# A change to a kernel

A Trainium2 kernel in Tile. Each change is traced through the code before it is run; then its result is given, and at the end why.

## The inputs

From the reference program:

~~~python
D_MODEL = 1024
BATCH = 1
SEQ = 256
DEPTH = 2
N_SUB = 3
HALF_STEP = 0.5
D_FF = 2816
CONV_WIDTH = 4
EPS = 1e-6
LRU_WIDTH = D_MODEL
LRU_HEADS = 8
LRU_BLOCK = LRU_WIDTH // LRU_HEADS
LRU_C = 8.0
SSD_WIDTH = D_MODEL
SSD_HEADDIM = 64
SSD_HEADS = SSD_WIDTH // SSD_HEADDIM
SSD_GROUPS = 2
SSD_STATE = 128
SSD_CHUNK = 128
SSD_CONV_DIM = SSD_WIDTH + 2 * SSD_GROUPS * SSD_STATE
HYB_SPLITS = (LRU_WIDTH, 2 * LRU_WIDTH, 2 * LRU_WIDTH + SSD_WIDTH, 2 * LRU_WIDTH + SSD_WIDTH + SSD_CONV_DIM)
HYB_IN = HYB_SPLITS[-1] + SSD_HEADS
HYB_OUT = LRU_WIDTH + SSD_WIDTH
MLSTM_WIDTH = 2 * D_MODEL
MLSTM_HEADS = 4
MLSTM_HEADDIM = MLSTM_WIDTH // MLSTM_HEADS
MLSTM_QKV_BLOCK = 4
MLSTM_CHUNK = 64
N_EVEN = (DEPTH + 1) // 2
N_ODD = DEPTH // 2
kernel_name = 'hybrid_rglru_ssd_mlstm_macaron_adaln'
~~~

The reference program's inputs, by name, type and shape:

~~~text
x: float32 [1, 256, 1024]
c: float32 [1, 1024]
ada_w: float32 [2, 1024, 9216]
ada_b: float32 [2, 9216]
norm_g: float32 [2, 3, 1024]
ffn_w_gate: float32 [2, 2, 1024, 2816]
ffn_w_up: float32 [2, 2, 1024, 2816]
ffn_w_down: float32 [2, 2, 2816, 1024]
hyb_w_in: float32 [1, 1024, 4624]
hyb_w_out: float32 [1, 2048, 1024]
lru_conv_w: float32 [1, 4, 1024]
lru_conv_b: float32 [1, 1024]
lru_wa: float32 [1, 8, 128, 128]
lru_ba: float32 [1, 1024]
lru_wx: float32 [1, 8, 128, 128]
lru_bx: float32 [1, 1024]
lru_lambda: float32 [1, 1024]
ssd_conv_w: float32 [1, 4, 1536]
ssd_conv_b: float32 [1, 1536]
ssd_dt_bias: float32 [1, 16]
ssd_a_log: float32 [1, 16]
ssd_d: float32 [1, 16]
ssd_norm_g: float32 [1, 1024]
mlstm_w_up: float32 [1, 1024, 4096]
mlstm_conv_w: float32 [1, 4, 2048]
mlstm_conv_b: float32 [1, 2048]
mlstm_wq: float32 [1, 512, 4, 4]
mlstm_wk: float32 [1, 512, 4, 4]
mlstm_wv: float32 [1, 512, 4, 4]
mlstm_w_gates: float32 [1, 6144, 8]
mlstm_b_gates: float32 [1, 8]
mlstm_norm_g: float32 [1, 2048]
mlstm_skip: float32 [1, 2048]
mlstm_w_down: float32 [1, 2048, 1024]
final_norm_g: float32 [1024]
~~~

## The kernel

This version passes the check below. Parts that the changes do not touch are left out, as marked.

~~~python
import math
from contextlib import ExitStack
import numpy as np
import concourse.bass as bass
import concourse.tile as tile
from concourse import mybir
from concourse._compat import with_exitstack
from concourse.masks import make_identity
F32 = mybir.dt.float32
F32R = mybir.dt.float32r
I32 = mybir.dt.int32
AF = mybir.ActivationFunctionType
ALU = mybir.AluOpType
AX = mybir.AxisListType
NOSYNC = mybir.DependencyInfo(mybir.DependencyClass.NoSync, mybir.DependencyReason.DATA)
P = 128
T = 256
D = 1024
ND = D // P
FF = 2816
NF = FF // P
EPS = 1e-6
BIG = 1e30
COLS = [
    ("ada_b", 6 * 24), ("norm_g", 6 * 8),
    ("lru_cw", 32), ("lru_cb", 8), ("lru_ba", 8), ("lru_bx", 8), ("lru_lam", 8),
    ("ssd_cw", 48), ("ssd_cb", 12), ("ssd_d", 8), ("ssd_g", 8),
    ("ml_cw", 64), ("ml_cb", 16), ("ml_g", 16), ("ml_skip", 16), ("fin_g", 8),
]
COL = {}
_o = 0
for _n, _w in COLS:
    COL[_n] = _o
    _o += _w
NCOL = _o
NF0 = 8
LRU_LAG = 2
VLAG, SLAG = 2, 2
BEGIN_ORDER = [(i, k) for k in range(6) for i in range(4)] + [(i, k) for i in range(4) for k in (6, 7)]
AHEAD = [0, 0, 0, 0, 0, 0]
FFN_TILES = NF * 16 + ND * NF
HYB_TILES = 36 * 8 + 16 + ND * 16
ML_TILES = 32 * 8 + ND * 16
SUB_TILES = [FFN_TILES, HYB_TILES, FFN_TILES, FFN_TILES, ML_TILES, FFN_TILES]
NTILE = sum(SUB_TILES)
PIECE = 8
PLACES = (("wloc", 192), ("whic", 320), ("wloa", 320), ("whia", 448), ("wlob", 448), ("whib", 64))
FIRST_PLACE = 64
LO_ROW = 384
ADA_PLAN = [
    (0, (17, 43), range(16, 40)), (0, (43, 65), range(48, 64)), (1, (26, 45), range(40, 48)),
    (2, (6, 60), range(64, 96)), (3, (6, 60), range(96, 136)), (5, (6, 40), range(136, 144)),
]
class Weights:
    LEAD = 4
    def __init__(self, tc, src, raw_pool, part_pool, pump):
        self.tc, self.nc, self.src, self.pump = tc, tc.nc, src, pump
        self.raw_pool, self.part_pool = raw_pool, part_pool
        self.pos = 0
        self.made = 0
        self.ahead = 0
        self.parts = {}
        self.splits = {}
        self.after = {}
    def _piece(self, i):
        nc = self.nc
        w = PIECE * P
        raw = self.raw_pool.tile([P, w], F32, tag="wraw", name=f"wraw{i}")
        nc.sync.dma_start(raw, self.src[i])
        hi, lo = (self.part_pool.tile([P, w], F32R, tag=f"{n}{'abc'[i % 3]}", name=f"{n}{i}") for n in ("whi", "wlo"))
        with self.tc.high_priority(offset=self.ahead):
            if i < 2:
                raw_hi = nc.scalar.copy(hi, raw)
                if i == 1:
                    self.tc.add_manual_dep(raw_hi.ins, self.first[1].ins.name, NOSYNC, reason="the first input first")
            else:
                raw_hi = nc.scalar.copy(hi, raw)
            self.last = nc.vector.tensor_tensor(out=lo, in0=raw, in1=hi.bitcast(F32), op=ALU.subtract)
        if i < 2:
            self.tc.add_manual_dep(self.last.ins, self.first[0].ins.name, NOSYNC, reason="the first input first")
        self.parts[i] = (hi, lo)
        self.splits[i] = (raw_hi, self.last)
        for n, ins in self.after.pop(i, ()):
            self._behind(i, n, ins)
    def _behind(self, i, n, ins):
        self.tc.add_manual_dep(self.splits[i][n].ins, ins.ins.name, NOSYNC, reason="the norm first")
    def behind(self, i, n, ins):
        if i in self.splits:
            self._behind(i, n, ins)
        else:
            self.after.setdefault(i, []).append((n, ins))
    def next(self):
        i, k = divmod(self.pos, PIECE)
        if k == 0:
            while self.made <= min(i + (self.LEAD if i >= 2 * NF0 - 3 else 1), NTILE // PIECE - 1):
                self._piece(self.made)
                self.made += 1
            self.parts.pop(i - 1, None)
            self.pump(i)
        self.pos += 1
        hi, lo = self.parts[i]
        return hi[:, k * P:(k + 1) * P], lo[:, k * P:(k + 1) * P]
@with_exitstack
def body(ctx: ExitStack, tc: tile.TileContext, a, out, dbg=None):
    nc = tc.nc
    PS = bass.MemoryType.PSUM
    cst = ctx.enter_context(tc.tile_pool(name="cst", bufs=1))
    xp = ctx.enter_context(tc.tile_pool(name="xp", bufs=1))
    rawp = ctx.enter_context(tc.tile_pool(name="rawp", bufs=4))
    partp = ctx.enter_context(tc.tile_pool(name="partp", bufs=2))
    at = FIRST_PLACE
    for tag, place in PLACES:
        if (place - at) % 512:
            partp.tile([P, (place - at) % 512 // 4], F32, name=f"pad_{tag}", bufs=1)
        partp.tile([P, PIECE * P], F32R, tag=tag, name=f"place_{tag}")
        at = place
    adap = ctx.enter_context(tc.tile_pool(name="adap", bufs=3))
    modp = ctx.enter_context(tc.tile_pool(name="modp", bufs=5))
    small = ctx.enter_context(tc.tile_pool(name="small", bufs=4))
    tmp = ctx.enter_context(tc.tile_pool(name="tmp", bufs=2))
    tmp.tile([P, 96], F32, name="tpad", bufs=1)
    ps_mm = ctx.enter_context(tc.tile_pool(name="ps_mm", bufs=4, space=PS))
    ps_ax = ctx.enter_context(tc.tile_pool(name="ps_ax", bufs=1, space=PS))
    def mm_bank(name):
        return ps_mm.tile([P, 512], F32, tag="mm", name=name)
    def ax_bank(name, tag="ax"):
        return ps_ax.tile([P, 512], F32, tag=tag, name=name, bufs=2 if tag == "ax" else 1)
    def any_bank(name, tag):
        return mm_bank(name) if tag == "mm" else ax_bank(name, tag)
    first = ExitStack()
    fpool = first.enter_context(tc.tile_pool(name="first", bufs=1, reuse_waits="tile"))
    crow = fpool.tile([1, D], F32, name="crow")
    nc.scalar.dma_start(crow, a["c"])
    xn = fpool.tile([P, 2, D], F32, name="xn")
    nc.sync.dma_start(xn[:, 0], a["x"][0:P, :])
    nc.sync.dma_start(xn[:, 1], a["x"][P:T, :])
    xall = xp.tile([P, ND, T], F32, name="x")
    cols = cst.tile([P, NCOL], F32, name="cols")
    xs_t = [xall[:, k, :] for k in range(ND)]
    hb = xp.tile([P, ND, 2 * LO_ROW], F32R, name="hb")
    xp.tile([P, 16], F32, name="xpad")
    hh, hl = hb[:, :, 0:T + 2], hb[:, :, LO_ROW:LO_ROW + T + 2]
    h = [hb[:, k, 0:2 * LO_ROW].rearrange("p (i t) -> p i t", i=2)[:, :, 0:T] for k in range(ND)]
    hx = [(hh[:, k, :], hl[:, k, :]) for k in range(ND)]
    def col(name, i):
        return cols[:, COL[name] + i:COL[name] + i + 1]
    ident = cst.tile([P, P], F32, name="ident")
    make_identity(nc, ident)
    eps = cst.tile([P, 1], F32, name="eps")
    nc.gpsimd.memset(eps, EPS)
    ones = cst.tile([P, P], F32, name="ones")
    nc.gpsimd.memset(ones, 1.0)
    cact = cst.tile([P, D], F32, name="cact")
    for i in range(2):
        b = mm_bank(f"c{i}")
        nc.tensor.matmul(b, ones[0:1, :], crow[:, 512 * i:512 * i + 512], start=True, stop=True)
        nc.scalar.activation(cact[:, 512 * i:512 * i + 512], b, AF.Silu)
    ss_in = fpool.tile([P, 2], F32, name="ss_in")
    for b in range(2):
        q = fpool.tile([P, D], F32, name=f"xsq{b}")
        nc.vector.scalar_tensor_tensor(out=q, in0=xn[:, b], scalar=1.0, in1=xn[:, b], op0=ALU.mult, op1=ALU.mult,
                                       accum_out=ss_in[:, b:b + 1])
    for k in range(0, ND, 2):
        b = mm_bank(f"xT{k}")
        for i in range(4):
            nc.tensor.transpose(b[:, i * P:(i + 1) * P], xn[:, i % 2, (k + i // 2) * P:(k + i // 2 + 1) * P], ident)
        nc.scalar.copy(xall[:, k:k + 2, :], b.rearrange("p (k t) -> p k t", k=2))
    tri = cst.tile([P, P], F32, name="tri")
    nc.gpsimd.affine_select(out=tri, in_=ones, pattern=[[1, P]], compare_op=ALU.is_ge, fill=0.0,
                            base=0, channel_multiplier=-1)
    mods = {}
    ada_raw = {}
    ADA_ORDER = [m for k in range(8) for m in (k, 8 + k)] + list(range(16, 24))
    def ada_block(b):
        s, r = divmod(b, 24)
        if s not in mods:
            mods[s] = modp.tile([P, 24], F32, tag="mod", name=f"mod{s}")
        raw = adap.tile([P, D], F32, tag="ada", name=f"ada{b}")
        nc.sync.dma_start(raw, a["adaT"][b])
        m = ADA_ORDER[r]
        nc.vector.scalar_tensor_tensor(out=raw, in0=raw, scalar=1.0, in1=cact, op0=ALU.mult, op1=ALU.mult,
                                       accum_out=mods[s][:, m:m + 1])
    starts = [0]
    for n in SUB_TILES:
        starts.append(starts[-1] + n // PIECE)
    due = {}
    for s, (lo, hi), jobs in ADA_PLAN:
        for i, b in enumerate(jobs):
            due.setdefault(starts[s] + lo + (hi - lo) * i // len(jobs), []).append(b)
    def pump(i):
        for b in due.get(i, ()):
            with tc.issue_after(W.last.ins if hasattr(W.last, "ins") else W.last):
                ada_block(b)
    W = Weights(tc, a["wst"], rawp, partp, pump)
    shifts, scales = {}, {}
    def mod_shift_scale(s):
        sh = shifts[s] = modp.tile([P, 8], F32, tag="shift", name=f"shift{s}")
        sc = scales[s] = modp.tile([P, 8], F32, tag="scale", name=f"scale{s}")
        m = mods[s]
        o, g = COL["ada_b"] + 24 * s, COL["norm_g"] + 8 * s
        nc.vector.tensor_tensor(out=sh, in0=m[:, 0:8], in1=cols[:, o:o + 8], op=ALU.add)
        nc.vector.tensor_tensor(out=sc, in0=m[:, 8:16], in1=cols[:, o + 8:o + 16], op=ALU.add)
        nc.vector.scalar_tensor_tensor(out=sc, in0=sc, scalar=1.0, in1=cols[:, g:g + 8], op0=ALU.add, op1=ALU.mult)
        return sh, sc
    def mod_gate(s, f):
        m = mods[s]
        o = COL["ada_b"] + 24 * s + 16
        g = modp.tile([P, 8], F32, tag="gate", name=f"gate{s}")
        nc.vector.tensor_tensor(out=g, in0=m[:, 16:24], in1=cols[:, o:o + 8], op=ALU.add)
        nc.vector.tensor_scalar(out=g, in0=g, scalar1=1.0, scalar2=f, op0=ALU.add, op1=ALU.mult)
        return g
    rsqrt_ends = []
    def rsqrt_small(v, shape, nm):
        w = small.tile(shape, F32, tag="rs_w", name=f"rsw_{nm}")
        y = small.tile(shape, F32, tag="rs_y", name=f"rsy_{nm}")
        nc.vector.tensor_scalar(out=w.bitcast(I32), in0=v.bitcast(I32), scalar1=1, scalar2=None,
                                op0=ALU.arith_shift_right)
        nc.vector.tensor_scalar(out=y.bitcast(I32), in0=w.bitcast(I32), scalar1=-1.0, scalar2=float(0x5F3759DF),
                                op0=ALU.mult, op1=ALU.add)
        for _ in range(3):
            nc.vector.tensor_tensor(out=w, in0=y, in1=y, op=ALU.mult)
            nc.vector.scalar_tensor_tensor(out=w, in0=w, scalar=-0.5, in1=v, op0=ALU.mult, op1=ALU.mult)
            end = nc.vector.scalar_tensor_tensor(out=y, in0=w, scalar=1.5, in1=y, op0=ALU.add, op1=ALU.mult)
        rsqrt_ends.append(end)
        return y
    def sum_tokens(acc, nm, tag):
        if isinstance(acc, list):
            pt = any_bank(f"rst_{nm}", tag)
            head = None
            for i, q in enumerate(acc):
                for b in range(2):
                    m = nc.tensor.matmul(pt[:, b:b + 1], q[:, b * P:(b + 1) * P], ones[:, 0:1],
                                         start=(i == b == 0), stop=(i == len(acc) - 1), skip_group_check=True)
                    if head is None:
                        head = m
                    elif i == 0:
                        tc.add_manual_dep(m.ins, head.ins.name, NOSYNC, reason="one start per bank")
        else:
            pt = acc
        return pt
    def rs_tokens(acc, n, nm, tag="ax"):
        pt = sum_tokens(acc, nm, tag)
        v = small.tile([P, 2], F32, tag="rs_v", name=f"rsv_{nm}")
        nc.vector.tensor_scalar(out=v, in0=pt[:, 0:2], scalar1=1.0 / n, scalar2=EPS, op0=ALU.mult, op1=ALU.add)
        return rsqrt_small(v, [P, 2], nm)
    def rs_bcast(acc, n, nm, tag="ax"):
        y = rs_tokens(acc, n, nm, tag)
        pb = any_bank(f"rsb_{nm}", tag)
        for b in range(2):
            nc.tensor.matmul(pb[:, b * P:(b + 1) * P], y[:, b:b + 1].to_broadcast([P, P]), ident,
                             start=True, stop=True)
        return pb[:, 0:T]
    def add_square(acc, x, i, n, nm):
        if i == 0:
            return nc.scalar.activation(acc[0], x, AF.Square).ins
        q = tmp.tile([P, T], F32, tag="sq", name=f"sq_{nm}")
        square = nc.scalar.activation(q, x, AF.Square).ins
        if i == n - 1:
            acc.append(q)
        else:
            nc.vector.tensor_tensor(out=acc[0], in0=acc[0], in1=q, op=ALU.add)
        return square
    def split(src, both):
        hi = both[:, 0, :]
        nc.scalar.copy(hi, src)
        nc.vector.tensor_tensor(out=both[:, 1, :], in0=src, in1=hi.bitcast(F32), op=ALU.subtract)
        return both
    def multiply(dst, both, start, stop):
        wh, wl = W.next()
        m = nc.tensor.matmul(dst, wh, both[:, 0, :], start=start, stop=False, skip_group_check=True)
        nc.tensor.matmul(dst, wh, both[:, 1, :], start=False, stop=False, skip_group_check=True)
        nc.tensor.matmul(dst, wl, both[:, 0, :], start=False, stop=stop, skip_group_check=True)
        return m
    def project(dst, rhs):
        for k, both in enumerate(rhs):
            multiply(dst, both, k == 0, k == len(rhs) - 1)
    def modulate_chunk(s, k, rs):
        sh, sc = shifts[s], scales[s]
        t = tmp.tile([P, T], F32, tag="v", name=f"ht{s}_{k}")
        mul = nc.vector.scalar_tensor_tensor(out=t, in0=xs_t[k], scalar=sc[:, k:k + 1], in1=rs,
                                             op0=ALU.mult, op1=ALU.mult)
        hi = nc.scalar.activation(h[k][:, 0, :], t, AF.Identity, bias=sh[:, k:k + 1])
        lo = nc.vector.scalar_tensor_tensor(out=h[k][:, 1, :], in0=t, scalar=sh[:, k:k + 1],
                                            in1=h[k][:, 0, :].bitcast(F32), op0=ALU.add, op1=ALU.subtract)
        return mul, hi, lo
    def scale_shift_columns(s):
        sh, _ = mod_shift_scale(s)
        shb = sh.unsqueeze(2).to_broadcast([P, 8, 2])
        nc.vector.tensor_copy(hh[:, :, T:T + 2], shb)
        nc.vector.tensor_tensor(out=hl[:, :, T:T + 2], in0=shb, in1=hh[:, :, T:T + 2].bitcast(F32), op=ALU.subtract)
    def scale_chunk(s, k):
        sc = scales[s]
        nc.scalar.activation(h[k][:, 0, :], xs_t[k], AF.Copy, scale=sc[:, k:k + 1])
        nc.vector.scalar_tensor_tensor(out=h[k][:, 1, :], in0=xs_t[k], scalar=sc[:, k:k + 1],
                                       in1=h[k][:, 0, :].bitcast(F32), op0=ALU.mult, op1=ALU.subtract)
    def begin(s, acc, nm):
        rs = xp.tile([P, T], F32, tag="rs", name=f"rs{s}")
# ... lines 298 to 315 left out
    def finish(b, rs, dst, nm):
        nc.vector.tensor_tensor(out=dst, in0=b[:, 0:T], in1=rs, op=ALU.mult)
        c = small.tile([P, 1], F32, tag="shc", name=f"shc_{nm}")
        nc.vector.tensor_copy(c, b[:, T:T + 1])
        return c
    def out_project(s, rhs, half, beside=None):
        acc = [xp.tile([P, T], F32, tag=f"ssq{s % 2}", name=f"ssq{s}")]
        banks = []
        if isinstance(rhs, tuple):
            *early, rhs = rhs
            for n, part in enumerate(early):
                for d in range(ND):
# ... lines 328 to 333 left out
                    for k, both in enumerate(part):
                        m = multiply(dst, both, n == 0 and k == 0 and d % 2 == 0, False)
                        if n == 0 and k == 0:
                            if d % 2 == 0:
                                head = m
                            else:
                                tc.add_manual_dep(m.ins, head.ins.name, NOSYNC, reason="one start per bank")
        for d in range(ND):
# ... lines 342 to 357 left out
            elif d == 5:
                root = small.tile([P, 1], F32, tag="root", name="root", bufs=1)
# ... lines 360 to 364 left out
    def ffn(s, acc, fp, during=None):
        ps = [None] * NF
        def parts_of(j, g):
            ps[j] = split(g, fp.tile([P, 2, T], F32R, tag="ph", name=f"ph{s}_{j}"))
        def evacuate(j, b):
            g = tmp.tile([P, T], F32, tag="t", name=f"fg{s}_{j}", bufs=5)
            nc.scalar.activation(g, b[:, 0:T], AF.Silu)
            nc.vector.tensor_tensor(out=g, in0=g, in1=b[:, T:2 * T], op=ALU.mult)
            parts_of(j, g)
        if s == 0:
            done = NF0
            rs = xp.tile([P, T], F32, tag="rs", name="rs0")
# ... lines 377 to 384 left out
            b1 = modp.tile([P, 8], F32, tag="gate", name="b1")
            o, g = COL["ada_b"], COL["norm_g"]
            nc.vector.tensor_scalar(out=b1, in0=cols[:, o + 8:o + 16], scalar1=1.0, scalar2=None, op0=ALU.add)
            for n, t in (("shift", shifts), ("scale", scales)):
                t[0] = modp.tile([P, 8], F32, tag=n, name=f"{n}0")
            for k in range(ND):
# ... lines 391 to 398 left out
                for j in range(NF0):
                    for i in range(2):
# ... lines 401 to 404 left out
                        elif k == 0:
                            tc.add_manual_dep(m.ins, heads[j].ins.name, NOSYNC, reason="one start per bank")
# ... lines 407 to 411 left out
        else:
# ... lines 413 to 415 left out
            for j in range(2):
                g = tmp.tile([P, T], F32, tag="t", name=f"fg{s}_{j}", bufs=5)
                cg = finish(banks[2 * j], rs, g, f"g{s}_{j}")
                u = tmp.tile([P, T], F32, tag="t", name=f"fu{s}_{j}", bufs=5)
# ... lines 420 to 434 left out
    def conv(dst, src, cw, cb, i, n):
        nc.scalar.activation(dst, src, AF.Identity, bias=cb, scale=cw(3))
        for j in (2, 1, 0):
            o = 3 - j
            nc.vector.scalar_tensor_tensor(out=dst[:, o:], in0=src[:, :T - o], scalar=cw(j), in1=dst[:, o:],
                                           op0=ALU.mult, op1=ALU.add)
    def log1p_series(e, shape, nm):
        d = small.tile(shape, F32, tag="l1d", name=f"l1d_{nm}", bufs=2)
        nc.vector.tensor_scalar(out=d, in0=e, scalar1=2.0, scalar2=None, op0=ALU.add)
        nc.vector.reciprocal(d, d)
        sv = small.tile(shape, F32, tag="l1s", name=f"l1s_{nm}", bufs=2)
        nc.vector.tensor_tensor(out=sv, in0=e, in1=d, op=ALU.mult)
        z = small.tile(shape, F32, tag="l1z", name=f"l1z_{nm}", bufs=2)
# ... lines 448 to 453 left out
    def exp_neg_abs(x, shape, nm):
        e = small.tile(shape, F32, tag="ena", name=f"ena_{nm}", bufs=2)
        nc.vector.scalar_tensor_tensor(out=e, in0=x, scalar=-1.0, in1=x, op0=ALU.mult, op1=ALU.min)
        nc.scalar.activation(e, e, AF.Exp)
        return e
    def hybrid(s, acc, sp, wk):
        ssd = sp.tile([P, 4096], F32, tag="ssd", name="ssd")
# ... lines 461 to 463 left out
        xs = sp.tile([P, 8, T], F32, name="ssd_x")
        sz = sp.tile([P, 8, T], F32, tag="ssd_z", name="ssd_z")
        xl = sp.tile([P, 8, T], F32, name="lru_x")
        aq = sp.tile([P, 2, 8, T], F32, tag="lru_aq", name="lru_aq")
# ... lines 468 to 470 left out
        for i in range(4):
            t = tmp.tile([P, T], F32, tag="t", name=f"bct{i}", bufs=5)
            first.append((t, finish(banks[i], rs, t, f"bc{i}")))
        def xbc(dst, src, ch):
            conv(dst, src, lambda j: col("ssd_cw", 12 * j + ch), col("ssd_cb", ch), ch, 12)
            nc.scalar.activation(dst, dst, AF.Silu)
# ... lines 477 to 479 left out
        hv = sp.tile([P, 2, 16], F32, name="hv")
        nc.gpsimd.dma_start(hv.rearrange("p i h -> p (i h)"), a["ssd_hv"][0:1, :].to_broadcast([P, 32]))
        wdt = wk.tile([P, 8, 16], F32, tag="dg", name="wdt", bufs=2)
        nc.gpsimd.dma_start(wdt, a["wdt"])
        wdh = sp.tile([P, 8, 16], F32R, name="wdh")
        nc.scalar.copy(wdh, wdt)
        wdl = sp.tile([P, 8, 16], F32R, name="wdl")
# ... lines 487 to 493 left out
        dtt = tmp.tile([P, T], F32, tag="t", name="dtt", bufs=5)[0:16]
# ... lines 495 to 498 left out
        dt = sp.tile([P, 2, 16], F32, name="dt")
# ... lines 500 to 514 left out
        acs = sp.tile([P, 2, 16], F32, name="acs")
        nc.vector.tensor_copy(acs, b[:, 0:32].rearrange("p (c h) -> p c h", c=2))
        dec = sp.tile([P, 16], F32, name="dec")
# ... lines 518 to 522 left out
        stk = sp.tile([48, T], F32R, name="stk")
# ... lines 524 to 527 left out
        hc = sp.tile([P, 8], F32, name="hc")
        hb = sp.tile([P, 16], F32, name="hb")
        o = COL["lru_ba"]
        sel = sp.tile([48, 16], F32R, name="sel")
# ... lines 532 to 544 left out
        bnat = sp.tile([P, 2 * P], F32, name="bnat")
# ... lines 546 to 551 left out
        cb = sp.tile([P, 2, 2, P], F32, name="cbt")
# ... lines 553 to 555 left out
        def ssd_values(g):
# ... lines 557 to 564 left out
            xw = wk.tile([P, 512], F32, tag="mt", name=f"xw{g}", bufs=3)
# ... lines 566 to 572 left out
        def lru_gates(c, part):
# ... lines 574 to 577 left out
            ti = tmp.tile([P, T], F32, tag="u", name=f"thi{c}")
# ... lines 579 to 583 left out
            t = tmp.tile([P, T], F32, tag="v", name=f"a2_{c}")
# ... lines 585 to 588 left out
        for c in range(8 + LRU_LAG):
            if c < 8:
# ... lines 591 to 593 left out
                parts[c] = split(xl[:, c, :], wk.tile([P, 2, T], F32R, tag="xlb", name=f"xlb{c}", bufs=LRU_LAG + 1))
# ... lines 595 to 603 left out
        for m in range(8):
# ... lines 605 to 610 left out
            mt = wk.tile([P, 2, 2, P], F32, tag="mt", name=f"mt{m}", bufs=3)
# ... lines 612 to 617 left out
            ce = wk.tile([P, 2, P], F32, tag="ce", name=f"ce{m}", bufs=2)
# ... lines 619 to 624 left out
            dg = wk.tile([P, P], F32, tag="dg", name=f"dg{m}", bufs=2)
# ... lines 626 to 639 left out
            if m % 4 == 0:
                gacc = [sp.tile([P, T], F32, name=f"gacc{g}")]
# ... lines 642 to 651 left out
        ysb = sp.tile([P, 8, 2, T], F32R, tag="ssd", name="ysb")
        ys = [split(xs[:, m, :], ysb[:, m]) for m in range(8)]
        yl, last = [], []
        def lru(n, c):
# ... lines 656 to 667 left out
            else:
                if c == 0:
                    last.append(sp.tile([P, 8, 2, T], F32R, tag="lru_aq", name="ylb"))
# ... lines 671 to 676 left out
    def mlstm_weights(pp, pw):
        NC = 16
        wc = pp.tile([P, 3, NC, 4], F32, name="wqkv")
        nc.gpsimd.dma_start(wc, a["ml_w"])
        wkr = pw.tile([P, NC, 4, 4], F32, name="wkr")
        nc.gpsimd.dma_start(wkr, a["ml_wkr"])
        bg = pp.tile([P, 8], F32, name="bg")
        nc.gpsimd.dma_start(bg, a["ml_bg"][0:1, :].to_broadcast([P, 8]))
        wqk = pp.tile([P, NC, 4], F32, name="wqk")
        pr = pw.tile([P, NC, 4, 4], F32, name="wqk_pr")
# ... lines 687 to 689 left out
        for i in range(3):
            r = pw.tile([P, NC, 8, 4], F32, tag="wgr", name=f"wgr{i}")
            nc.gpsimd.dma_start(r, a["ml_wg"][i])
            nc.vector.tensor_tensor(out=r, in0=r, in1=wc[:, i].unsqueeze(2).to_broadcast([P, NC, 8, 4]), op=ALU.mult)
            g = pp.tile([P, NC, 8], F32, name=f"wg{i}")
# ... lines 695 to 699 left out
    def mlstm(s, acc, sp, wk, weights):
        NC = 16
        wc, wqk, wcg, wvg, bg = weights
        half = [sp.tile([P, 4224], F32, tag=f"half{i}", name=f"half{i}")[:, 0:2048 + 2056] for i in range(2)]
# ... lines 704 to 706 left out
        bmask = sp.tile([P, 32, 4], F32, name="bmask")
# ... lines 708 to 711 left out
        mb = sp.tile([P, T], F32, name="mb")
# ... lines 713 to 715 left out
        sel = sp.tile([36, 4], F32R, name="sel4")
        with tc.issue_after(W.normed.ins):
            nc.vector.tensor_tensor(out=sel, in0=ident[0:36, 0:4], in1=ident[0:36, 32:36], op=ALU.add)
        xc = sp.tile([P, NC, T], F32, name="xc")
# ... lines 720 to 722 left out
        gp = sp.tile([P, 2, 20, 8], F32, name="gparts")
        ssb = []
        def convolve(c):
            if c < 4:
                src = xm[c]
                nc.scalar.activation(src, src, AF.Identity, bias=first[c])
            else:
                b = mm_bank(f"up{c}")
                project(b[:, 0:T], h)
                src = b[:, 0:T]
                nc.scalar.copy(xm[c], src)
            conv(xc[:, c, :], src, lambda j: col("ml_cw", 16 * j + c), col("ml_cb", c), c, 16)
            nc.scalar.activation(xc[:, c, :], xc[:, c, :], AF.Silu)
        qps = {}
        def values(c):
            hd = c // 4
            ve = wk.tile([P, 136], F32, tag="ve", name=f"ve{c}", bufs=2)
# ... lines 740 to 749 left out
            we = wk.tile([P, P], F32, tag="we", name=f"we{c}", bufs=2)
# ... lines 751 to 755 left out
            if c % 4 == 0:
                qps[hd] = wk.tile([P, 4, 264], F32, tag="qp", name=f"qp{hd}", bufs=4)
# ... lines 758 to 760 left out
        def scores(hd):
# ... lines 762 to 768 left out
            t = sp.tile([P, 384], F32, name=f"ssb{hd}")
# ... lines 770 to 783 left out
        gs = sp.tile([P, 2, 8], F32, name="gsum")
        nc.vector.tensor_reduce(out=gs, in_=gp.rearrange("p b c g -> p b g c"), axis=AX.X, op=ALU.add)
        nc.vector.tensor_tensor(out=gs, in0=gs, in1=bg.unsqueeze(1).to_broadcast([P, 2, 8]), op=ALU.add)
        fx = sp.tile([P, 2, 4], F32, name="fx")
# ... lines 788 to 795 left out
        fc = sp.tile([P, 2, 4], F32, name="fcum")
        nc.vector.tensor_copy(fc, b[:, 0:8].rearrange("p (b h) -> p b h", b=2))
        en = sp.tile([P, 2, 4], F32, name="en")
# ... lines 799 to 802 left out
        er = tmp.tile([P, T], F32, tag="t", name="erow", bufs=5)[0:4]
        nc.vector.tensor_copy(er, b[0:4, 0:T])
        gm = tmp.tile([P, T], F32, tag="t", name="gmax", bufs=5)[0:4]
        nc.vector.tensor_tensor_scan(out=gm, data0=er, data1=er, initial=0.0, op0=ALU.max, op1=ALU.max)
        stk = sp.tile([36, T], F32R, name="stk4")
# ... lines 808 to 813 left out
        em = sp.tile([P, 2, 4], F32, name="em")
# ... lines 815 to 818 left out
        def attend(i):
            num = half[i][:, 0:2048].rearrange("p (h b n) -> p h b n", h=2, b=2)
            mv = sp.tile([P, 2, 2, 2], F32, name=f"mv{i}")
            den = sp.tile([P, 2, 2], F32, name=f"den{i}")
            for j in range(2):
# ... lines 824 to 826 left out
                w = wk.tile([P, 384], F32, tag="wt", name=f"wt{hd}", bufs=2)
# ... lines 828 to 834 left out
                for tb in range(2):
# ... lines 836 to 842 left out
                    stt = small.tile([P, 2, 6], F32, tag="bst", name=f"bst{hd}{tb}")
# ... lines 844 to 849 left out
            r = sp.tile([P, 2, 2], F32, name=f"mlr{i}")
# ... lines 851 to 853 left out
            v = small.tile([P, 2, 2], F32, tag="mlv", name=f"mlv{i}")
# ... lines 855 to 864 left out
        def merge(i):
            num = halves[i]
            for q in range(8):
                c = 8 * i + q
                b = ax_bank(f"hT{c}", ("p", "q")[c % 2])
                for tb in range(2):
                    nc.tensor.transpose(b[:, tb * P:(tb + 1) * P], num[:, q // 4, tb, q % 4 * P:(q % 4 + 1) * P], ident)
                nc.scalar.activation(xc[:, c, :], xc[:, c, :], AF.Copy, scale=col("ml_skip", c))
                nc.vector.scalar_tensor_tensor(out=xc[:, c, :], in0=b[:, 0:T], scalar=col("ml_g", c), in1=xc[:, c, :],
                                               op0=ALU.mult, op1=ALU.add)
# ... lines 875 to 878 left out
        for c in range(NC):
            if c % 8 == 0:
                yb.append(sp.tile([P, 8, 2, T], F32R, tag=f"half{c // 8}", name=f"yb{c // 8}"))
            b = mm_bank(f"zz{c}")
            project(b[:, 0:T], h)
            if c % 4 == 0:
                sz = wk.tile([P, 4, 264], F32, tag="qp", name=f"sz{c // 4}", bufs=4)
# ... lines 886 to 894 left out
    for s in range(6):
        W.ahead = AHEAD[s]
        kind = ("ffn", "hyb", "ffn", "ffn", "ml", "ffn")[s]
        if s == 3:
            pp = outer.enter_context(tc.tile_pool(name="mlp", bufs=1, reuse_waits="tile"))
        with ExitStack() as sc:
            if kind == "ffn":
                fp = sc.enter_context(tc.tile_pool(name=f"ffn{s}", bufs=NF, reuse_waits="tile"))
                fp.tile([P, 56 if s in (2, 5) else 48], F32, name=f"pad{s}", bufs=1)
                during = None
                if s == 3:
                    pw = sc.enter_context(tc.tile_pool(name="mlpw", bufs=1, reuse_waits="tile"))
# ... lines 907 to 909 left out
            elif kind == "hyb":
                sp = sc.enter_context(tc.tile_pool(name="hyb", bufs=1, reuse_waits="tile"))
                sp.tile([P, 184], F32, name="pad1")
                wk = sc.enter_context(tc.tile_pool(name="hybw", bufs=8, reuse_waits="tile"))
                wk.tile([P, 104], F32, name="pad2", bufs=1)
                ys, beside = hybrid(s, acc, sp, wk)
            else:
                sp = sc.enter_context(tc.tile_pool(name="ml", bufs=1, reuse_waits="tile"))
                sp.tile([P, 48], F32, name="pad4")
                wk = sc.enter_context(tc.tile_pool(name="mlw", bufs=16, reuse_waits="tile"))
# ... lines 920 to 925 left out
    op = ctx.enter_context(tc.tile_pool(name="outp", bufs=1, reuse_waits="tile"))
    res = op.tile([P, 2, D], F32, name="res")
    pt = sum_tokens(acc, "fin", "mm")
    v = small.tile([P, 2], F32, tag="rs_v", name="rsv_fin")
    rs = small.tile([P, 2], F32, tag="rs_y", name="rsy_fin")
    w = small.tile([P, 2], F32, tag="rs_w", name="rsw_fin")
# ... lines 932 to 951 left out
def _tiles_in(w):
    k, n = w.shape
    return w.reshape(k // P, P, n // P, P).transpose(2, 0, 1, 3)
def _columns(v):
    return v.reshape(-1, P).T
# ... lines 957 to 960 left out
    def put(t):
        t = t.reshape(-1, ND, P, P)
        tiles.append(np.stack([t[i, k] for i, k in BEGIN_ORDER]))
        tiles.append(t[4:].reshape(-1, P, P))
    def ffn(l, j):
        gu = np.stack([_tiles_in(i["ffn_w_gate"][l, j]), _tiles_in(i["ffn_w_up"][l, j])], axis=1)
        if l == 0 and j == 0:
            tiles.append(gu[:NF0].transpose(2, 0, 1, 3, 4).reshape(-1, P, P))
            tiles.append(gu[NF0:].reshape(-1, P, P))
        else:
            put(gu)
        tiles.append(_tiles_in(i["ffn_w_down"][l, j]).reshape(-1, P, P))
# ... lines 973 to 1006 left out
    def compact(w):
        return w.reshape(16, P, -1).transpose(1, 0, 2)
# ... lines 1009 to 1021 left out
def kernel(**inputs):
    import concourse.bacc as bacc
    from concourse.bass_utils import run_bass_kernel_spmd
    arrays = layouts(inputs)
    nc = bacc.Bacc("TRN2", target_bir_lowering=False, num_devices=1, dynamic_dma_scratch_size=4096)
    args = {n: nc.dram_tensor(f"in_{n}_dram", v.shape, mybir.dt.from_np(v.dtype), kind="ExternalInput").ap()
            for n, v in arrays.items()}
    out = nc.dram_tensor("out_0_dram", (T, D), F32, kind="ExternalOutput").ap()
    with tile.TileContext(nc) as tc:
        body(tc, args, out)
    r = run_bass_kernel_spmd(nc, [{f"in_{n}_dram": v for n, v in arrays.items()}], core_ids=[0])
    return r.results[0]["out_0_dram"].reshape(1, T, D)
~~~

## The check

Each version is built for the chip and then run in the instruction-level simulator with its race detector on. The run must end, and the outputs must be finite and agree with the reference within bounds. A version can fail by a data race, a semaphore race, a deadlock, NaN or inf, wrong values, a read of memory that it has not written, or a refusal by the build. The simulator fills memory that was never written with NaN and refuses most reads of bytes that still belong to an earlier tile. Tile gives a tile its slot at its first write; tiles of one tag take their slots in the order in which the code first writes them, while other ready work may be reordered; a deadlock over slots is found when the kernel is built. The race detector takes semaphore waits and drains, with what follows from them, as order. Queue order serves between TensorE's matmuls and transposes, except in the row-tile case below; on another engine it does not order a compute instruction's write after an earlier compute instruction's read, whatever the distance. It also counts as data races, when nothing orders them, two engines on one PSUM bank and 32-partition quadrant, reads included; two matmuls from different row tiles of one tiling mode into one bank and quadrant; and two Pool instructions in which different Q7 cores both read or both write the same 16 partitions, the cores being counted from each operand's start partition. A wait on an engine's compute instruction covers its earlier compute instructions. Most reads of SBUF or PSUM bytes last written under another tensor's name are refused, padding included.

## Change 1, to the kernel above

~~~diff
--- before.py
+++ after.py
@@ -49,7 +49,7 @@
 LO_ROW = 384
 ADA_PLAN = [
     (0, (17, 43), range(16, 40)), (0, (43, 65), range(48, 64)), (1, (26, 45), range(40, 48)),
-    (2, (6, 60), range(64, 96)), (3, (6, 60), range(96, 136)), (5, (6, 40), range(136, 144)),
+    (2, (6, 60), range(64, 104)), (3, (6, 60), range(104, 136)), (5, (6, 40), range(136, 144)),
 ]
 class Weights:
     LEAD = 4
~~~

### Trace

1. The diff has one hunk, in `ADA_PLAN`.
   - The sub-block 2 entry becomes `range(64, 104)`, so 40 jobs instead of 32 in window (6, 60).
   - The sub-block 3 entry becomes `range(104, 136)`, so 32 jobs instead of 40 in the same window.
   - Touched through `due` and `pump`: the DMA `nc.sync.dma_start(raw, a["adaT"][b])`, tag "ada" (3 slots), tag "mod" (5 slots), and the accumulator column `mods[s][:, m:m + 1]`. No PSUM bank, shape or hand-written semaphore is touched.

2. Coverage: is any block lost or run twice? The plan now gives 16..39, 48..63, 40..47, 64..103, 104..135 and 136..143. Together these are 16..143, each once. Blocks 0..15 are started by left-out lines, which the hunk does not change. Every column of every `mods` tile keeps one writer.

3. Do the new trigger indices get reached? Sub-block 2 has 22*16 + 8*22 = 528 tiles, or 66 pieces. `starts` is 0, 66, 120, 186, 252, so sub-block 2 covers pieces 120..185. The trigger is `starts[s] + lo + (hi - lo) * i // len(jobs)`.
   - Job 0 (b=64) falls at 126.
   - Job 20 (b=84) falls at 120+6+27 = 153.
   - Job 39 (b=103) falls at 120+6+52 = 178.

   In sub-block 3, b=104 falls at 192, b=120 (index 16) at 186+6+27 = 219, and b=135 (index 31) at 186+6+52 = 244. `next` calls `self.pump(i)` at each piece start, and every index lies inside its sub-block. With 54 positions for at most 40 jobs, no position gets two blocks.

4. Is any modulation value read before it is written? The mapping is `s, r = divmod(b, 24)`.
   - `mods[2]` gate columns are b=64..71. The last moves from offset 17 to 6 + 54*7//40 = 15.
   - `mods[3]` shift and scale columns are b=72..87. The last moves from offset 44 to 6 + 54*23//40 = 37. Its gates end with b=95 (index 31), moved from 58 to 47.
   - `mods[4]` shift and scale columns are b=96..111. Blocks 96..103 now run in sub-block 2, and b=111 is index 7 of sub-block 3, at offset 17 against 26 before. Its gates end at b=119, offset 6 + 54*15//32 = 31 against 37 before.
   - `mods[5]` shift and scale columns end at b=135, offset 58 both before and after.

   No block is later than in the passing version, so a consumer placed in the left-out parts of `out_project` or `begin` still follows its writers in the code.

5. Does the earlier creation of `mods[4]` run out of slots? Tag "mod" has `bufs=5`. `mods[0]` to `mods[4]` are five tiles, so `mods[4]` takes the untouched fifth slot when b=96 (index 32) writes it at offset 6+43 = 49 of sub-block 2. `mods[5]` is the sixth, first written at b=120 in sub-block 3, offset 33 against 38 before. It needs the slot of `mods[0]`, whose readers are the modulation and gate of sub-block 0, traced long before. The order of first writes stays 0,1,2,3,4,5. `modp` opens on `ctx`, so creating a tile in one sub-block and reading it in the next is legal.

6. Can the denser stream in sub-block 2 close a cycle over "ada"? Each block DMAs into one of three slots, then one VectorE op reads and overwrites that raw tile. The next user waits for that op. The op is placed behind `W.last`, the split of piece i+4. That split needs the part slots of piece i-2 (three suffixes times two buffers), whose matmuls were traced earlier. All these edges point backward.

7. There is one forward-looking edge: `behind` can put a split after a norm instruction traced later. Could an ada op needed by that norm sit behind such a split? The last job of sub-block 2 is at offset 58 in both versions, with pieces made to offset 62, short of 66 where sub-block 3's weights begin. The values for norm 3 finish at offset 37, behind the split of offset 41, earlier than before. In sub-block 3 the last job again has offset 58, and norm 4's values end at 17. No new forward edge reaches an ada op.

8. Data order: the VectorE op writes `raw` in place and an accumulator column. The DMA that refills the slot is ordered by the semaphores generated from tile accesses. `cact` and `cols` are constants. Operand shapes are the same [P, D] fp32 in SBUF, legal for VectorE. Pool sizes do not change.

9. Weighing: nothing found fails. The riskiest new access is the write of `mods[4]` during sub-block 2 while `mods[0]` to `mods[3]` may still hold slots. `modp = ctx.enter_context(tc.tile_pool(name="modp", bufs=5))` closes it. The lines placing `mod_gate`, `mod_shift_scale` and `W.behind` are left out, but every block keeps or advances its position. The forecast is that the version passes.

Verdict before the run: it passes the check (chance of passing: 94 in 100).

### Result

The version passed the check.

## Why change 1 passed

A near version read memory that it had not written, or went out of bounds:

~~~text
RuntimeError: Attempt to read data for sbuf tensor mod5_9261 (id: 1196) accessed memory that's potentially conflicting with
  - mod0_187 (line 177, id: 23)
~~~

From that version to this one:

~~~diff
--- before.py
+++ after.py
@@ -50,5 +50,5 @@
 ADA_PLAN = [
     (0, (17, 43), range(16, 40)), (0, (43, 65), range(48, 64)), (1, (26, 45), range(40, 48)),
-    (2, (6, 60), range(64, 96)), (3, (6, 60), range(96, 128)), (4, (33, 47), range(128, 136)), (5, (6, 40), range(136, 144)),
+    (2, (6, 60), range(64, 104)), (3, (6, 60), range(104, 136)), (5, (6, 40), range(136, 144)),
 ]
 class Weights:
~~~

The easiest place to break was the set of `mods[5]` shift and scale columns, blocks 120 to 135. `mod_shift_scale` reads `m[:, 0:8]` and `m[:, 8:16]`, so all 16 accumulator columns must be written first. Here `(3, (6, 60), range(104, 136))` keeps them in sub-block 3. Block 135 is job 31 of 32, at offset 6 + 54*31//32 = 58 of 66 pieces, before sub-block 4 begins.

The near version put 128 to 135 in `(4, (33, 47), range(128, 136))`, at offsets 33 to 45 of 48. By `ADA_ORDER` those are columns 4, 12, 5, 13, 6, 14, 7 and 15, all shift and scale. `mods[5]` is the sixth "mod" tile in a pool with `bufs=5`, so it reuses the slot of `mods[0]`. Columns not yet written still held the old tile's bytes, which is the pair that the message names, `mod5` and `mod0`. The reader is likely `mod_shift_scale(5)`, but the call of `scale_shift_columns` that leads to it is in left-out lines and the message does not print the instruction.

The rule comes from the check and the message: most reads of SBUF or PSUM bytes last written under another tensor's name are refused. The other move, blocks 96 to 103 into sub-block 2, brings eight `mods[4]` columns forward into the fifth slot; the denser spacing and the shifted job indices make no other block later.

On a chip. No chip run of this version is shown, and a pass in the simulator leaves that open.

The trace in hindsight. The forecast was right. Step 4 decided it: no block moves later, and block 135 stays at offset 58. A recount of the positions in steps 3, 4, 5 and 7 agrees with the code. Step 9 names the first write of `mods[4]` as the riskiest access; the near run points instead to the `mods[5]` columns, which step 4 covers. Steps 4, 5 and 7 lean on left-out lines for where `mod_gate`, `scale_shift_columns` and `W.behind` are called. The result settles, for this build and simulator run, that no slot deadlock and no read before a write follows.

To carry over. When blocks of a spread-out schedule move between windows, compute each block's new position and compare the last one that fills a tile's read columns with that tile's first reader, above all where the tile reuses an older tile's slot.
